# A change to a kernel

A Trainium2 kernel in raw Bass. Each change is traced through the code before it is run; then its result is given, and at the end why.

## The inputs

From the reference program:

~~~python
D_MODEL = 1024
BATCH = 1
SEQ = 256
DEPTH = 2
DEC_BATCH = 8
DEC_SEQ = 4
PAST_LEN = 2048
PAGE_SIZE = 128
N_MIXERS = 2
N_CONV_LAYERS = (DEPTH + N_MIXERS - 1) // N_MIXERS
N_RET_LAYERS = DEPTH // N_MIXERS
CONV_DIM = D_MODEL
CONV_WIDTH = 3
RET_HEADS = 4
RET_DK = D_MODEL // RET_HEADS
RET_DV = 2 * RET_DK
RET_CHUNK = 128
ROPE_BASE = 10000.0
N_MEM = 256
XA_HEADS = 4
XA_DIM = D_MODEL // XA_HEADS
XA_WIDTH = XA_HEADS * XA_DIM
N_GROUPS = 4
EXPERTS_PER_GROUP = 8
N_EXPERTS = N_GROUPS * EXPERTS_PER_GROUP
TOP_K_IN_GROUP = 2
EXPERT_FF = 256
EPS = 1e-6
CONV_MIX_W = 3 * CONV_DIM
CONV_IN = CONV_MIX_W + XA_WIDTH
CONV_OUT_IN = CONV_DIM + XA_WIDTH
RET_MIX_W = 2 * RET_HEADS * RET_DK + 2 * RET_HEADS * RET_DV
RET_IN = RET_MIX_W + XA_WIDTH
RET_OUT_IN = RET_HEADS * RET_DV + XA_WIDTH
kernel_name = 'hybrid_conv_retention_hmoe_step'
_drawn_inputs = setup_inputs
def setup_inputs(seed: int = 0) -> dict:
    key = jax.random.key(seed)
    ks = jax.random.split(key, 24)
    f32 = jnp.float32
    def nrm(k, shape, scale):
        return jax.random.normal(k, shape, f32) * scale
    return {
        'x_prompt': nrm(ks[0], (BATCH, SEQ, D_MODEL), 1.0),
        'x_sample': nrm(ks[1], (DEC_BATCH, DEC_SEQ, D_MODEL), 1.0),
        'state_conv': nrm(ks[2], (N_CONV_LAYERS, DEC_BATCH, CONV_WIDTH - 1, CONV_DIM), 1.0),
        'state_ret': nrm(ks[3], (N_RET_LAYERS, DEC_BATCH, RET_HEADS, RET_DK, RET_DV), 0.25),
        'cache_mem_k': nrm(ks[4], (DEPTH, DEC_BATCH, N_MEM, XA_HEADS, XA_DIM), 1.0),
        'cache_mem_v': nrm(ks[5], (DEPTH, DEC_BATCH, N_MEM, XA_HEADS, XA_DIM), 1.0),
        'mem_prompt': nrm(ks[6], (BATCH, N_MEM, D_MODEL), 1.0),
        'norm_mix': 1.0 + nrm(ks[7], (DEPTH, D_MODEL), 0.02),
        'norm_ffn': 1.0 + nrm(ks[8], (DEPTH, D_MODEL), 0.02),
        'mem_norm': 1.0 + nrm(ks[9], (DEPTH, D_MODEL), 0.02),
        'w_mem_kv': nrm(ks[10], (DEPTH, D_MODEL, 2 * XA_WIDTH), D_MODEL ** -0.5),
        'conv_w_in': nrm(ks[11], (N_CONV_LAYERS, D_MODEL, CONV_IN), D_MODEL ** -0.5),
        'conv_w': nrm(ks[12], (N_CONV_LAYERS, CONV_WIDTH, CONV_DIM), CONV_WIDTH ** -0.5),
        'conv_w_out': nrm(ks[13], (N_CONV_LAYERS, CONV_OUT_IN, D_MODEL), CONV_OUT_IN ** -0.5),
        'ret_w_in': nrm(ks[14], (N_RET_LAYERS, D_MODEL, RET_IN), D_MODEL ** -0.5),
        'ret_gn': 1.0 + nrm(ks[15], (N_RET_LAYERS, RET_HEADS * RET_DV), 0.02),
        'ret_w_out': nrm(ks[16], (N_RET_LAYERS, RET_OUT_IN, D_MODEL), RET_OUT_IN ** -0.5),
        'moe_w_group': nrm(ks[17], (DEPTH, D_MODEL, N_GROUPS), D_MODEL ** -0.5),
        'moe_w_router': nrm(ks[18], (DEPTH, D_MODEL, N_EXPERTS), D_MODEL ** -0.5),
        'moe_w_gate_up': nrm(ks[19], (DEPTH, N_EXPERTS, D_MODEL, 2 * EXPERT_FF), D_MODEL ** -0.5),
        'moe_w_down': nrm(ks[20], (DEPTH, N_EXPERTS, EXPERT_FF, D_MODEL), EXPERT_FF ** -0.5),
        'final_norm': 1.0 + nrm(ks[21], (D_MODEL,), 0.02),
    }
def setup_inputs(seed=0):
    import zlib
    import numpy as np
    out = dict(_drawn_inputs(seed))
    spreads = {}
    factors = {'mem_norm': 2.768, 'ret_gn': 3.099, 'final_norm': 2.752}
    for name, (base, spread) in spreads.items():
        noise = np.random.default_rng([zlib.crc32(name.encode()), seed]).standard_normal(out[name].shape)
        drawn = base * np.exp(spread * noise) if base else spread * noise
        out[name] = __import__('jax').numpy.asarray(drawn.astype(out[name].dtype))
    for name, factor in factors.items():
        out[name] = (out[name] * factor).astype(out[name].dtype)
    return out
~~~

## The kernel

This version passes the check below. Parts that the changes do not touch are left out, as marked.

~~~python
from contextlib import ExitStack
import numpy as np
import concourse.bass as bass
from concourse import mybir
F32 = mybir.dt.float32
I32 = mybir.dt.int32
U32 = mybir.dt.uint32
ALU = mybir.AluOpType
ACT = mybir.ActivationFunctionType
AX = mybir.AxisListType
P = 128
D = 1024
KD = D // P
TP, NB, NS = 256, 8, 4
TD = NB * NS
T = TP + TD
PAST = 2048
NM = 256
H = 4
DV = 512
FF = 256
NE, NG = 32, 4
EPG = NE // NG
EPS = 1e-6
# ... lines 25 to 31 stand in the diff
PACKS = NE // PK
SPILL_PE = {"picked": 1, "turned": 2, "gate_up": 3, "gates_turned": 4, "act_turned": 5, "rows": 6}
SPILL_DVE = {"began": 1, "selected": 2, "gated": 3, "x_out": 7, "xt_out": 9, "gates_out": 10, "silu": 11, "act": 12,
             "actT_out": 13, "rows_out": 15, "added": 23}
STEP_PE, STEP_DVE = 14, 22
FIRST = ((0, 2), (2, 4), (4, 8))
PIECE = (0, 0, 1, 1, 2, 2, 2, 2)
BIG = 3.0e38
BLK = [(0, 128), (128, 128), (256, 32)]
LOGG = [float(np.log1p(-np.exp2(-5.0 - h))) for h in range(H)]
SEQ_A = ([("kv0", c) for c in range(4)] + [("cin", c) for c in range(8)] + [("kc0", c) for c in range(4)]
         + [("vc0", c) for c in range(4)] + [("cout", c) for c in range(4)])
MEMORY_IN = {1: 1, 3: 2, 5: 3}
def pack_sequence(l):
    out = []
    for i in range(PACKS):
        out += [("gu", (l, i, c)) for c in range(4)]
        if l == 0 and i == 0:
            out.append(("kv1", 0))
        if l == 0 and i in MEMORY_IN:
            out.append(("kv1", MEMORY_IN[i]))
        out += [("dn", (l, i, n)) for n in range(2)]
    return out
SEQ_B = ([("rin", 0)]
         + [x for h in range(H) for x in [("rin", 3 * h + c) for c in (1, 2, 3)] + [("st", 2 * h + f) for f in range(2)]]
         + [("rin", 13)]
         + [("kc1", c) for c in range(4)] + [("vc1", c) for c in range(4)] + [("rout", c) for c in range(8)])
SEQ = SEQ_A + pack_sequence(0) + SEQ_B + pack_sequence(1)
EXTRA = {("gu", (0, 1, 1)): 0, ("gu", (0, 1, 2)): 4, ("gu", (1, 1, 1)): 1, ("gu", (1, 1, 2)): 2, ("gu", (1, 1, 3)): 3,
         ("gu", (0, 0, 3)): 5, ("gu", (1, 0, 3)): 6, ("rout", 7): 7,
         ("dn", (1, 2, 1)): 8, ("gu", (1, 3, 0)): 9, ("dn", (0, 2, 1)): 10,
         ("dn", (0, 2, 0)): 11}
LOADED_AHEAD_OF = {("gu", (0, 1, 0)): (("gu", (0, 1, 1)), ("gu", (0, 0, 3))), ("gu", (0, 1, 3)): (("gu", (0, 1, 2)),),
                   ("gu", (0, 3, 0)): (("dn", (0, 2, 1)), ("dn", (0, 2, 0))),
                   ("gu", (1, 0, 0)): (("rout", 7), ("gu", (1, 1, 1))),
                   ("dn", (1, 1, 1)): (("gu", (1, 1, 2)), ("gu", (1, 0, 3)), ("gu", (1, 1, 3))),
                   ("gu", (1, 3, 1)): (("dn", (1, 2, 1)), ("gu", (1, 3, 0)))}
HELD_BEFORE = {("dn", (1, 2, 1)): ("gu", (1, 1, 1)), ("gu", (1, 3, 0)): ("gu", (1, 1, 2)),
               ("dn", (0, 2, 1)): ("gu", (0, 1, 1)), ("dn", (0, 2, 0)): ("gu", (0, 1, 2))}
SPLIT = ("gu", (1, 2, 0))
RING = [name for name in SEQ if name not in EXTRA]
AT = {name: n for n, name in enumerate(RING)}
SPILL_AT = {("dn", (l, PACKS - 1, 1)): l for l in range(2)}
def constant_columns():
    cols = [("ident", P), ("ones", P), ("tri", P), ("cos", T), ("sin", T),
            ("decay", H * 2 * P), ("dmask", TD), ("inner", H * NS), ("tail", 2 * H), ("kvm", 2 * H), ("fold", P),
            ("neghalf", 3), ("thr", PASSES - 1), ("slots", CAP)]
# ... lines 79 to 93 left out
def build(nc, a):
    with ExitStack() as ctx:
# ... lines 96 to 105 left out
        xT_ = sb("xT", KD * T)
        hT_ = sb("hT", KD * T)
        small = sb("small", 64)
        arena = sb("arena", 20992)
        bank = [ctx.enter_context(nc.psum_tensor(f"bank{i}", [P, 512], F32)) for i in range(8)]
        def C(name, rows=P):
            o, w = CC[name]
            return cst[0:rows, o:o + w]
# ... lines 114 to 117 left out
            return arena[:, off:off + n]
        def v3(ap, k):
            return ap.rearrange("p (k t) -> p k t", k=k)
        HM1, KTO, VO, SQO, CATO, PHO, QMO = 0, 2048, 4096, 6144, 8448, 15360, 18688
        xT, hT = v3(xT_[:, :], KD), v3(hT_[:, :], KD)
        hm1 = v3(ar(HM1, KD * NM), KD)
        KT = v3(ar(KTO, 2048), 8)
        V = v3(ar(VO, 2048), 2)
        sq = v3(ar(SQO, KD * T), KD)
        cat = v3(ar(CATO, 24 * T), 24)
        memT = v3(ar(CATO, KD * NM), KD)
        hm0 = v3(ar(CATO + 2048, KD * NM), KD)
        hmu = v3(ar(CATO + 4096, KD * NM), KD)
        qx = v3(ar(PHO, 8 * T), 8)
        qm_ = ar(QMO, 8 * T)
        qm = v3(qm_, 8)
        qm_diag = qm.rearrange("p h (b x) -> p h b x", x=TD + NS)[:, :, :, 0:NS]
        c_sb = [ar(SQO + 288 * i, T) for i in range(2)]
        full = [ar(SQO + 576 + 306 * i, 306) for i in range(2)]
        yc = [ar(SQO + 1188 + 288 * i, T) for i in range(2)]
        stc = v3(ar(PHO + 2304, 128), 8)
        cvp = v3(ar(PHO + 2432, 16), 8)
        cvs = v3(ar(PHO + 2448, 128), 8)
        Pm = [hT_[:, 256 * i:256 * i + 256] for i in range(2)]
        PT = [v3(hT_[:, 512 + 512 * i:1024 + 512 * i], 2) for i in range(2)]
        od = hT_[:, 1536:1792]
        mx, nb_, rs, rr = (small[:, 9 * i:9 * i + 9] for i in range(4))
        qTh, kTh = v3(ar(PHO, 576), 2), v3(ar(PHO + 576, 576), 2)
        vtok = v3(ar(PHO + 2304, 1024), 2)
        s1, on = v3(ar(HM1, 1024), 2), v3(ar(HM1 + 1024, 1024), 2)
        ktail, ST = v3(ar(SQO, 512), 2), ar(SQO + 512, 384)
        rot = ar(SQO + 896, 288)
        dec = CATO + 16 * T
        early = v3(ar(CATO + 2048, KD * T), KD)
        cosr, sinr = ar(SQO + 1184, T), ar(SQO + 1472, T)
        vdec, odec, ocr = ar(dec, 512), ar(dec + 512, 512), ar(dec + 1024, 512)
        kvar = [ar(dec + 1536 + 256 * i, 256) for i in range(2)]
        STd = ar(dec + 2048, TD)
        th = [ar(SQO + 1184 + 288 * i, T) for i in range(2)]
        bn6, mv, gv = small[:, 36:48], small[:, 48:52], small[:, 52:56]
        idle = small[0:1, 62:63]
        nrm = ar(PHO + 2752, 576)
        ms, rstd = nrm[:, 0:288], nrm[:, 288:576]
        ro = [PHO]
        def rt(n, dt=F32):
            x = ar(ro[0], n)
            ro[0] += n
            return x if dt == F32 else x.bitcast(dt)
        rlx = v3(bank[0][:, 0:120], 3)
        rlg, rle = rlx[:, :, 0:NG], rlx[:, :, NG:NG + NE]
        em8, e8 = (v3(rt(24), 3) for _ in range(2))
        ei8 = v3(rt(24, U32), 3)
        g4, lg4 = v3(rt(12), 3), v3(rt(12), 3)
        gmax, gf, ng, ne, gs, es, fr = (rt(3) for _ in range(7))
        pen = v3(rt(12), 3)
        lem = rt(96).rearrange("p (b g e) -> p b g e", b=3, g=NG)
        ef, pe2, idxf = (v3(rt(6), 3) for _ in range(3))
        oh = rt(192).rearrange("p (b k e) -> p b k e", b=3, k=2)
        prod = rt(192).rearrange("p (b k e) -> p b k e", b=3, k=2)
        M, Gm = v3(rt(96), 3), v3(rt(96), 3)
        cmx, cgt, npf = rt(1), rt(PASSES - 1), rt(1)
        rk = v3(rt(3 * NE), 3)
        router = rt(576)
        wr_sb, lpart = router[:, 0:288], router[:, 288:576]
        ms3, rstd3 = rt(3), rt(3)
        npass = small[:, 60:62].bitcast(I32)
        ROUTE = 1728
        assert ro[0] <= PHO + ROUTE and PHO + ROUTE + 3072 <= 20992
        XGO = CATO + 2048 + SLOT
        htok_ = v3(ar(PHO + ROUTE, 2048), 2)
        htok = [htok_[:, b, :] for b in range(2)]
        htok3 = ar(PHO + ROUTE + 2048, 256)
        yo, xg = ar(CATO, 1024), ar(CATO + 1024, 1024)
        onehot = ar(SQO, 3 * P).rearrange("p (b c s) -> p b c s", b=3, c=PK)
        gated = ar(SQO + 384, 3 * P).rearrange("p (b c s) -> p b c s", b=3, c=PK)
        onehot_m, gated_m = v3(ar(SQO, 3 * P), 3), v3(ar(SQO + 384, 3 * P), 3)
        act_, tg = ar(SQO + 768, FF), ar(SQO + 1024, FF)
        actT = v3(ar(SQO + 1280, FF), 2)
        GT = ar(SQO + (KD - 1) * T, T)
        xgT = v3(ar(XGO, 1024), KD)
        xgT_x, xg_x = v3(ar(HM1, 1024), KD), ar(HM1 + 1024, 1024)
        def slot(s):
            return ring[:, s * SLOT:(s + 1) * SLOT]
        def landed(eng, name):
            n = AT[name]
            eng.wait_ge(S(f"landed{n % R}"), 16 * (n // R + 1))
            return slot(n % R)
        def beside(name):
            half, waves = SLOT // 2, CC["cos"][0]
            return {0: (ar(CATO + 2048, half), ar(CATO + 4096, half)),
                    1: (ar(KTO, half), ar(VO, half)),
                    2: (ar(CATO + 2048, half), ar(CATO + 4096, half)),
                    3: (hT_[:, 0:half], ar(HM1, half)),
                    4: (hT_[:, 0:half], ar(VO, half)),
                    5: (ar(CATO, 1024), ar(SQO + 768, 1536), ar(QMO + 1472, 512), ar(KTO + 1024, 1024)),
                    6: (ar(CATO, 1024), ar(SQO + 768, 1536), router[:, 0:512], cst[:, waves:waves + 1024]),
                    7: (ar(HM1, 2048), cst[:, waves:waves + 1024]),
                    8: (ar(KTO, SLOT),), 9: (ar(CATO + 2048, SLOT),), 10: (ar(CATO + 2048, SLOT),),
                    11: (hT_[:, 0:half], ar(VO, half))}[EXTRA[name]]
        def first_half():
            waves = CC["cos"][0]
            return ar(PHO + ROUTE + 2304, 1536), cst[:, waves + 1088:waves + 1600]
        def beside_in(name):
            home, loads = {0: ("cat_home", 2), 10: ("cat_home", 3), 2: ("cat_home", 5), 9: ("cat_home", 6),
                           1: ("memory_home", 2), 8: ("memory_home", 3), 4: ("h_home", 2), 11: ("h_home", 4), 3: ("h_home", 6),
                           5: ("mixed_home", 4), 6: ("mixed_home", 8), 7: ("rout_home", 2)}[EXTRA[name]]
# ... lines 224 to 258 left out
        def _(sp):
# ... lines 260 to 361 left out
        def _(pe):
# ... lines 363 to 401 left out
            def attention(i):
# ... lines 403 to 423 left out
                def turn(q):
# ... lines 425 to 429 left out
                    for mb in range(2):
                        mm = pe.transpose(bank[3 + q % 2][:, mb * P:(mb + 1) * P], Pm[q % 2][:, mb * P:(mb + 1) * P],
                                          C("ident"))
# ... lines 433 to 484 left out
                for dt in range(2):
                    mm = pe.transpose(bank[0][:, dt * P:(dt + 1) * P], od[:, dt * P:(dt + 1) * P], C("ident"))
# ... lines 487 to 510 left out
            def partial_logits(i, k):
# ... lines 512 to 514 left out
                pe.wait_ge(S("scaled"), KD * i + k + 1)
                pe.matmul(bank[6][0:NG + NE, 0:T], wr[:, k, :], hT[:, k, :], start=(k == 0), stop=(k == KD - 2),
                          skip_group_check=True).then_inc(S("partial"), 1)
            def turn_scaled(i, k):
                if k >= 2:
                    pe.wait_ge(S("htok_out"), KD * i + k - 1)
                for b in range(2):
                    mm = pe.transpose(bank[5 + 2 * (k % 2)][:, b * P:(b + 1) * P], hT[:, k, b * P:(b + 1) * P],
                                      C("ident"))
                if k < KD - 2:
                    mm.then_inc(S("h_turned"), 1)
                else:
                    decode_rows(k % 2)
            def decode_rows(half):
                for g in range(4):
                    mm = pe.matmul(bank[5 + 2 * half][32 * g:32 * g + 32, 2 * P:3 * P], hT[:, 2 * g + half, TP:T],
                                   C("ident"), start=True, stop=True, skip_group_check=True)
                mm.then_inc(S("h_turned"), 1)
            def token_sums(k):
                for b in range(2):
                    pe.matmul(bank[1][:, b:b + 1], sq[:, k, b * P:(b + 1) * P], C("ones")[:, 0:1],
                              start=(k == 0 and b == 0), stop=(k == KD - 1), skip_group_check=True)
                for g in range(4):
                    mm = pe.matmul(bank[1][32 * g:32 * g + 32, 2:3], sq[:, k, TP:T], C("ones")[:, 0:1],
                                   start=False, stop=(k == KD - 1), skip_group_check=True)
                return mm
            def partial_sums(i):
                E = NG + NE
                pe.wait_ge(S("squares_added"), 2 * i + 3)
                pe.wait_ge(S("res_add"), KD * i + 5)
                token_sums(0)
                pe.wait_ge(S("partial_out"), i + 1)
                for b, (t0, n) in enumerate(BLK):
                    pe.matmul(bank[0][0:n, 40 * b:40 * b + E], lpart[0:E, t0:t0 + n], C("ident", E)[:, 0:E],
                              start=(b == 0), stop=False, skip_group_check=True)
            def last_sums(i):
                E, k = NG + NE, KD - 1
                wr = v3(wr_sb, KD)
                pe.wait_ge(S("scaled"), KD * i + KD)
                for b, (t0, n) in enumerate(BLK):
                    mm = pe.matmul(bank[0][0:n, 40 * b:40 * b + E], hT[:, k, t0:t0 + n], wr[:, k, :],
                                   start=False, stop=True, skip_group_check=True)
                mm.then_inc(S("logits"), 1)
                pe.wait_ge(S("squared"), KD * NORM[f"ffn{i}"] + KD)
                token_sums(k).then_inc(S("ffn_sums"), 1)
                turn_scaled(i, k)
            def route(i):
# ... lines 562 to 569 stand in the diff
                pe.matmul(ranks[:, 0:2, :], C("tri"), M[:, 0:2, :], start=True, stop=False, skip_group_check=True)
                pe.matmul(ranks[:, 1:3, :], C("ones"), M[:, 0:1, :].to_broadcast([P, 2, NE]), start=False,
                          stop=False, skip_group_check=True)
                pe.matmul(ranks[:, 2, :], C("ones"), M[:, 1, :], start=False, stop=False, skip_group_check=True)
                for g in range(4):
                    pe.matmul(ranks[32 * g:32 * g + 32, 2, :], C("tri", TD)[:, 0:TD], M[0:TD, 2, :], start=False,
                              stop=True, skip_group_check=True)
                pe.matmul(ranks[:, 3, :], C("fold", TD), M[0:TD, 2, :], start=False, stop=True,
                          skip_group_check=True).then_inc(S("ranks"), 1)
                if i == 0:
                    memory_kv(1, 0, (1,))
                else:
                    pe.matmul(bank[3][:, :], C("ident"), xT_[:, 0:512], start=True, stop=True)
            def count_chosen():
                for bb, (t0, n) in enumerate(BLK):
                    mm = pe.matmul(bank[4][:, 0:NE], C("ones", n), M[0:n, bb, :], start=(bb == 0),
                                   stop=(bb == 2), skip_group_check=True)
                mm.then_inc(S("counted"), 1)
            def picked_decode():
                for m in range(4):
                    r = slice(32 * m, 32 * m + 32)
                    pe.matmul(bank[X_BANKS[m]][:, 0:256], onehot_m[r, 2, :], htok3[r, :], start=True, stop=False,
                              skip_group_check=True)
            def picked_prompt(m):
                for b in range(2):
                    mm = pe.matmul(bank[X_BANKS[m]][:, 0:256], onehot_m[:, b, :], htok[b][:, m * 256:(m + 1) * 256],
                                   start=False, stop=(b == 1), skip_group_check=True)
                return mm
            def gate_up_landed(L, i, c):
                name = ("gu", (L, i, c))
                if name in EXTRA:
                    pe.wait_ge(*beside_in(name))
                    return blocks(beside(name))
                if name == SPLIT:
                    pe.wait_ge(S("half_home"), 32)
                    return blocks(first_half() + (landed(pe, name)[:, SLOT // 2:SLOT],))
                return blocks((landed(pe, name),))
            def down_landed(L, i, n):
                name = ("dn", (L, i, n))
                if name in EXTRA:
                    pe.wait_ge(*beside_in(name))
                    return beside(name)
                return (landed(pe, name),)
            def gate_up_chunk(c, w, xt):
                for kk in range(2):
                    k = 2 * c + kk
                    for e in range(PK):
# ... lines 617 to 636 left out
            def turn_gates():
                for b, (t0, n) in enumerate(BLK):
                    mm = pe.transpose(bank[7][:, t0:t0 + n], gated_m[0:n, b, :], C("ident", n)[:, 0:n])
                return mm
            def turn_act():
                for f in range(2):
                    mm = pe.transpose(bank[3][:, f * P:(f + 1) * P], act_[:, f * P:(f + 1) * P], C("ident"))
                return mm
            def turn_picked(n, src):
                for k in range(4):
                    mm = pe.transpose(bank[n][:, k * P:(k + 1) * P], src[:, (4 * n + k) * P:(4 * n + k + 1) * P],
                                      C("ident"))
# ... lines 649 to 651 left out
            def experts(L):
                def pick(i):
                    pe.wait_ge(S("selected"), PACKS * L + i + 1)
                    if i >= 2:
                        pe.wait_ge(S("y_out_a"), PACKS * L + i - 1)
                        pe.wait_ge(S("y_out_d"), PACKS * L + i - 1)
                    picked_decode()
                    for m in range(4):
                        picked_prompt(m).then_inc(S("x_picked"), 1)
                def turn_x(i):
                    for n in range(2):
                        pe.wait_ge(S("xg_out_a"), 2 * PACKS * L + 2 * i + n + 1)
                        pe.wait_ge(S("xg_out_d"), 2 * PACKS * L + 2 * i + n + 1)
                        turn_picked(n, xg).then_inc(S("xg_turned"), 1)
                def combine(i, part=range(KD)):
                    pe.wait_ge(S("gt_out"), PACKS * L + i + 1)
                    for o in part:
                        if o == 0:
                            pe.wait_ge(S("y_out_a"), PACKS * L + i + 1)
                        if o == 0 and i:
                            pe.wait_ge(S("y_added"), KD * PACKS * L + KD * i)
                        if o == 4:
                            pe.wait_ge(S("y_out_d"), PACKS * L + i + 1)
                        if o == 6 and L == 1 and i == PACKS - 1:
                            pe.wait_ge(S("y_out_a"), 2 * PACKS + 1)
                        if o == 1 and i != PACKS - 2:
                            pe.wait_ge(S("actT_out"), PACKS * L + min(i + 2, PACKS))
                        if o >= 3:
                            pe.wait_ge(S("y_added"), KD * PACKS * L + KD * i + o - 2)
                        spread(o, SPREAD[i == PACKS - 2][o % 3]).then_inc(S("spread"), 1)
                def last_quarters():
                    i = PACKS - 1
                    pe.wait_ge(S("last_half"), 16)
                    down_quarter(0, slot(AT[RING[-1]] % R)).then_inc(S("y_sum"), 1)
                    down_quarter(1, landed(pe, RING[-1])).then_inc(S("y_sum"), 1)
                    combine(i, (4, 5))
                    pe.wait_ge(S("squares_added"), 6)
                    final_sums((0,), "squared", KD * NORM["final"])
                    combine(i, (6, 7))
                    final_sums(range(4, KD), "squared", KD * NORM["final"]).then_inc(S("final_sum"), 1)
                pe.wait_ge(S("htok_scaled"), 3 * (L + 1))
                pick(0)
                turn_x(0)
                for i in range(PACKS):
                    if i == PACKS - 1:
                        pe.wait_ge(S(f"npass{L}"), 1)
                        more = pe.value_load(npass[0:1, L:L + 1], min_val=0, max_val=PASSES - 1)
                    pe.wait_ge(S("xt_out_a"), PACKS * L + i + 1)
                    if i >= 2:
                        pe.wait_ge(S("y_added"), KD * PACKS * L + KD * (i - 1))
# ... lines 702 to 709 stand in the diff
                    if i + 1 < PACKS:
                        pick(i + 1)
                    if i == 0:
                        pe.wait_ge(S(f"npass{L}"), 1)
                    if L == 0 and i == 0:
                        memory_kv(1, 1)
                        pe.wait_ge(S("kv1_out"), 1)
                    if L == 0 and i in MEMORY_IN:
                        j = 2 * MEMORY_IN[i]
                        pe.wait_ge(S("kv1_out"), j)
                        memory_kv(1, j)
                        memory_kv(1, j + 1)
                    pe.wait_ge(S("gated"), PACKS * L + i + 1)
                    if i:
                        pe.wait_ge(S("gt_out"), PACKS * L + i)
                    turn_gates().then_inc(S("gt_turned"), 1)
                    if L == 0 and i in MEMORY_IN:
                        pe.wait_ge(S("kv1_out"), 2 * MEMORY_IN[i] + 2)
                    pe.wait_ge(S("act_ready"), PACKS * L + i + 1)
                    turn_act().then_inc(S("act_turned"), 1)
                    if i and i < PACKS - 1:
                        combine(i - 1)
                    if i + 1 < PACKS:
                        turn_x(i + 1)
                    pe.wait_ge(S("actT_out"), PACKS * L + i + 1)
                    for n in range(2):
                        if i == PACKS - 1 and L == 1 and n == 1:
                            last_quarters()
                            break
                        down_half(n, down_landed(L, i, n)).then_inc(S("y_sum"), 1)
                        if i == PACKS - 1:
                            combine(i, range(4 * n, 4 * n + 4))
                with pe.If(more > 0):
                    pe.wait_ge(S("y_added"), KD * PACKS * L + KD * PACKS)
                    with pe.Fori(0, more) as p:
                        with pe.Fori(0, PACKS) as i:
                            it = p * PACKS + i
                            pe.wait_ge(S(f"spill_dve{L}"), it * STEP_DVE + SPILL_DVE["selected"])
                            picked_decode()
                            for m in range(4):
                                mm = picked_prompt(m)
                            mm.then_inc(S(f"spill_pe{L}"), 1)
                            pe.wait_ge(S(f"spill_dve{L}"), it * STEP_DVE + SPILL_DVE["x_out"])
                            turn_picked(0, xg_x)
                            turn_picked(1, xg_x).then_inc(S(f"spill_pe{L}"), 1)
                            pe.wait_ge(S(f"spill_dve{L}"), it * STEP_DVE + SPILL_DVE["xt_out"])
                            for c in range(4):
# ... lines 757 to 871 left out
            def keys_and_scores(h):
# ... lines 873 to 875 left out
                for c in range(2):
                    for dt in range(2):
                        mm = pe.transpose(bank[7][:, (2 * c + dt) * P:(2 * c + dt + 1) * P],
                                          kTh[:, dt, c * P:(c + 1) * P], C("ident"))
# ... lines 880 to 895 left out
                for dt in range(2):
                    for j in range(4):
                        mm = pe.matmul(bank[5][32 * j:32 * j + 32, dt * P:(dt + 1) * P], kTh[:, dt, dec_t],
                                       C("ident"), start=True, stop=True, skip_group_check=True)
# ... lines 900 to 940 left out
            def turn_outputs(h):
                for c in range(2):
                    pe.wait_ge(S("r_normed"), 2 * h + c + 1)
                    for e in range(4):
                        mm = pe.transpose(bank[5 + c][:, e * P:(e + 1) * P], on[:, c, e * P:(e + 1) * P], C("ident"))
# ... lines 946 to 956 left out
            def last_drained(c, o):
# ... lines 958 to 963 left out
                else:
                    if o == 2:
                        pe.wait_ge(S("r_normed"), 9)
                        for e in range(4):
                            mm = pe.transpose(bank[7][:, e * P:(e + 1) * P], on[:, 0, e * P:(e + 1) * P], C("ident"))
# ... lines 969 to 980 left out
        def _(act):
# ... lines 982 to 1001 left out
            def residual_squares(i):
                for k in range(KD):
                    if k:
                        rows_out(i, k - 1)
                    if k == KD - 1:
                        act.wait_ge(S("partial"), (KD - 1) * (i + 1))
                        act.activation(lpart[0:NG + NE, :], bank[6][0:NG + NE, 0:T], ACT.Copy) \
# ... lines 1009 to 1066 left out
            def route(i):
# ... lines 1068 to 1076 left out
                for b in range(3):
                    act.activation(g4[:, b, :], lg4[:, b, :], ACT.Exp, bias=ng[:, b:b + 1],
# ... lines 1079 to 1083 left out
            def experts(L):
                def picked_out(i):
                    for m in (0, 2):
                        act.wait_ge(S("x_picked"), 4 * PACKS * L + 4 * i + m + 1)
                        act.activation(xg[:, m * 256:(m + 1) * 256], bank[X_BANKS[m]][:, 0:256], ACT.Copy) \
                           .then_inc(S("xg_out_a"), 1)
                def turned_out(i):
                    act.wait_ge(S("xg_turned"), 2 * PACKS * L + 2 * i + 1)
                    act.activation(xgT[:, 0:4, :], v3(bank[0][:, :], 4), ACT.Copy).then_inc(S("xt_out_a"), 1)
                picked_out(0)
                turned_out(0)
                for i in range(PACKS):
# ... lines 1096 to 1100 left out
                    if i + 1 < PACKS:
                        picked_out(i + 1)
# ... lines 1103 to 1110 left out
                    if i + 1 < PACKS:
                        turned_out(i + 1)
# ... lines 1113 to 1211 left out
        def _(dve):
# ... lines 1213 to 1280 left out
                    ins = dve.tensor_copy(cat[:, xo:xo + 8, TP:T].rearrange("p (h d) t -> p h d t", d=2)[:, :, dt, :],
                                          bank[0][:, dt * P:(dt + 1) * P].rearrange("p (h t) -> p h t", h=H))
                    if dt == 0:
                        V_(ins)
                ins.then_inc(S("cat_out"), 1)
                dve.wait_ge(S("cat_out"), i + 1)
                dve.wait_ge(S("pv_out"), 4 * i + 4)
                dve.nop().then_inc(S("cat_ready"), 1)
            def residual(i):
                V_(dve.memset(lg4, 0.0))
                for o in range(KD):
                    dve.wait_ge(S("proj"), 8 * i + o + 1)
                    dve.tensor_tensor(xT[:, o, :], xT[:, o, :], bank[1 + o % 4][:, 0:T], ALU.add) \
                       .then_inc(S("res_add"), 1)
                    dve.wait_ge(S("res_add"), 8 * i + o + 1)
                    dve.tensor_scalar(hT[:, o, :], xT[:, o, :], G(f"ffn{i}")[:, o:o + 1], None, ALU.mult) \
                       .then_inc(S("scaled"), 1)
                    add_square(f"ffn{i}", T, o)
            def route(i):
                dve.wait_ge(S("logits"), i + 1)
                V_(dve.tensor_reduce(gmax, rlg, AX.X, ALU.max))
                V_(dve.tensor_tensor(pen, rlg, gmax.unsqueeze(2).to_broadcast([P, 3, NG]), ALU.is_equal))
                V_(dve.scalar_tensor_tensor(out=pen, in0=C("slots")[:, 0:NG].unsqueeze(1).to_broadcast([P, 3, NG]),
                                            scalar=-float(NE + 1), in1=pen, op0=ALU.add, op1=ALU.mult))
                V_(dve.tensor_reduce(gf, pen, AX.X, ALU.min))
                V_(dve.tensor_tensor(pen, pen, gf.unsqueeze(2).to_broadcast([P, 3, NG]), ALU.not_equal))
                V_(dve.scalar_tensor_tensor(out=lem, in0=pen.unsqueeze(3).to_broadcast([P, 3, NG, EPG]), scalar=-BIG,
                                            in1=rle.rearrange("p b (g e) -> p b g e", g=NG),
                                            op0=ALU.mult, op1=ALU.add))
                lemf = lem.rearrange("p b g e -> p b (g e)")
                for b in range(3):
                    dve.max(em8[:, b, :], lemf[:, b, :]).then_inc(S("top"), 1)
                for b in range(3):
                    dve.wait_ge(S("top"), 3 * i + b + 1)
                    ins = dve.max_index(ei8[:, b, :], em8[:, b, :], lemf[:, b, :])
                V_(ins)
                V_(dve.tensor_scalar(ef, ei8[:, :, 0:2], 1.0, None, ALU.add))
                V_(dve.tensor_tensor(oh, C("slots").unsqueeze(1).unsqueeze(1).to_broadcast([P, 3, 2, NE]),
                                     ef.unsqueeze(3).to_broadcast([P, 3, 2, NE]), ALU.is_equal))
                dve.tensor_tensor(M, oh[:, :, 0, :], oh[:, :, 1, :], ALU.add).then_inc(S("chosen"), 1)
                dve.tensor_copy(lg4[:, 0:2, :], rlg[:, 0:2, :])
                dve.tensor_copy(lg4[0:TD, 2, :], rlg[0:TD, 2, :]).then_inc(S("g_logits"), 1)
                dve.wait_ge(S("chosen"), i + 1)
                dve.wait_ge(S("ranks"), i + 1)
                ranks = v3(bank[5][:, 0:4 * NE], 4)
                dve.scalar_tensor_tensor(out=rk[:, 0:2, :], in0=ranks[:, 0:2, :], scalar=1.0, in1=M[:, 0:2, :],
                                         op0=ALU.add, op1=ALU.mult)
# ... lines 1328 to 1339 stand in the diff
                V_(dve.tensor_tensor(fr, pe2[:, :, 0], pe2[:, :, 1], ALU.add))
                V_(dve.tensor_tensor(fr, fr, gs, ALU.mult))
                V_(dve.reciprocal(fr, fr))
                V_(dve.tensor_scalar(fr, fr, 0.5, None, ALU.mult))
                V_(dve.tensor_tensor(pe2, pe2, fr.unsqueeze(2).to_broadcast([P, 3, 2]), ALU.mult))
                for k in range(2):
                    V_(dve.tensor_tensor(prod[:, :, k, :], oh[:, :, k, :],
                                         pe2[:, :, k].unsqueeze(2).to_broadcast([P, 3, NE]), ALU.mult))
                V_(dve.tensor_tensor(Gm, prod[:, :, 0, :], prod[:, :, 1, :], ALU.add))
            def passes_known(i):
                dve.wait_ge(S("counted"), i + 1)
                V_(dve.tensor_reduce(cmx[0:1, :], bank[4][0:1, 0:NE], AX.X, ALU.max))
                V_(dve.tensor_scalar(cgt[0:1, :], C("thr")[0:1, :], cmx[0:1, 0:1], None, ALU.is_lt))
                V_(dve.tensor_reduce(npf[0:1, :], cgt[0:1, :], AX.X, ALU.add))
                dve.tensor_copy(npass[0:1, i:i + 1], npf[0:1, :]).then_inc(S(f"npass{i}"), 1)
            def chosen_slots(e):
                return dve.tensor_tensor(onehot, C("slots").unsqueeze(1).unsqueeze(1).to_broadcast([P, 3, PK, CAP]),
                                         rk[:, :, bass.ds(e, PK)].unsqueeze(3).to_broadcast([P, 3, PK, CAP]),
                                         ALU.is_equal)
            def slot_gates(e):
                return dve.tensor_tensor(gated, onehot,
                                         Gm[:, :, bass.ds(e, PK)].unsqueeze(3).to_broadcast([P, 3, PK, CAP]), ALU.mult)
            def silu_up(done):
                done(dve.scalar_tensor_tensor(out=tg, in0=tg, scalar=1.0, in1=bank[2][:, 0:FF],
                                              op0=ALU.add, op1=ALU.mult))
                return dve.tensor_tensor(act_, tg, bank[2][:, FF:2 * FF], ALU.mult)
            def add_rows(o, b):
                return dve.tensor_tensor(xT[:, o, :], xT[:, o, :], bank[b][:, 0:T], ALU.add)
            def experts(L):
                def select(i):
                    chosen_slots(PK * i).then_inc(S("selected"), 1)
                def gates(i):
                    dve.wait_ge(S("selected"), PACKS * L + i + 1)
                    slot_gates(PK * i).then_inc(S("gated"), 1)
                def picked_out(i):
                    for m in (1, 3):
                        dve.wait_ge(S("x_picked"), 4 * PACKS * L + 4 * i + m + 1)
                        dve.tensor_copy(xg[:, m * 256:(m + 1) * 256], bank[X_BANKS[m]][:, 0:256]).then_inc(S("xg_out_d"), 1)
                def turned_out(i):
                    dve.wait_ge(S("xg_turned"), 2 * PACKS * L + 2 * i + 2)
                    dve.tensor_copy(xgT[:, 4:8, :], v3(bank[1][:, :], 4)).then_inc(S("xt_out_d"), 1)
                def add_pack(i, part=range(KD)):
                    for o in part:
# ... lines 1383 to 1392 stand in the diff
                for i in range(PACKS):
                    if i == PACKS - 1:
                        dve.wait_ge(S(f"npass{L}"), 1)
                        more = dve.value_load(npass[0:1, L:L + 1], min_val=0, max_val=PASSES - 1)
                    if i == PACKS - 1:
                        add_pack(i - 1)
                    dve.wait_ge(S("tanh"), PACKS * L + i + 1)
                    silu_up(lambda ins: V_(ins)).then_inc(S("act_ready"), 1)
                    if i + 1 < PACKS:
                        picked_out(i + 1)
                    dve.wait_ge(S("act_turned"), PACKS * L + i + 1)
                    dve.tensor_copy(actT, v3(bank[3][:, 0:FF], 2)).then_inc(S("actT_out"), 1)
                    if i and i < PACKS - 1:
                        add_pack(i - 1)
                    if i + 1 < PACKS:
                        turned_out(i + 1)
                        dve.wait_ge(S("gt_turned"), PACKS * L + i + 1)
                        gates(i + 1)
                    if i + 2 < PACKS:
                        dve.wait_ge(S("gated"), PACKS * L + i + 2)
                        select(i + 2)
                    if i == PACKS - 1:
                        add_pack(i, range(4))
                    if i == PACKS - 1 and L == 1:
                        for k in range(1, 4):
                            dve.wait_ge(S("squared"), KD * NORM["final"] + k + 1)
                            ins = dve.tensor_tensor(hT[:, 0, :], hT[:, 0, :], hT[:, k, :], ALU.add)
                            if k < 3:
                                V_(ins)
                        ins.then_inc(S("squares_added"), 1)
                    dve.wait_ge(S("y_sum"), 2 * PACKS * L + 2 * i + 2)
                    if i == PACKS - 1 and L == 1:
                        dve.tensor_copy(yo[:, 512:768], bank[6][:, 0:256]).then_inc(S("y_out_d"), 1)
                    else:
                        dve.tensor_copy(yo[:, 512:1024], bank[6][:, :]).then_inc(S("y_out_d"), 1)
                add_pack(PACKS - 1, range(4, KD))
                with dve.If(more > 0):
                    dve.wait_ge(S("y_added"), KD * PACKS * L + KD * PACKS)
                    dve.memset(cmx[0:1, :], 0.0).then_inc(S(f"spill_dve{L}"), 1)
                    with dve.Fori(0, more) as p:
                        dve.tensor_scalar(rk, rk, -float(CAP), None, ALU.add).then_inc(S(f"spill_shift{L}"), 1)
                        with dve.Fori(0, PACKS) as i:
                            it = p * PACKS + i
                            dve.wait_ge(S(f"spill_shift{L}"), p + 1)
                            chosen_slots(i * PK).then_inc(S(f"spill_dve{L}"), 1)
                            dve.wait_ge(S(f"spill_dve{L}"), it * STEP_DVE + SPILL_DVE["selected"])
                            slot_gates(i * PK).then_inc(S(f"spill_dve{L}"), 1)
# ... lines 1440 to 1634 left out
        def _(pool):
# ... lines 1636 to 1686 left out
def constants():
# ... lines 1688 to 1693 left out
    put("ident", np.eye(P))
# ... lines 1695 to 1722 left out
def lay_out(x):
# ... lines 1724 to 1755 left out
    o["wr"] = np.ascontiguousarray(w.reshape(2, KD, P, NG + NE).transpose(0, 2, 1, 3).reshape(2, P, KD * 36))
# ... lines 1757 to 1786 left out
~~~

## The check

Each version is built for the chip and then run in the instruction-level simulator with its race detector on. The run must end, and the outputs must be finite and agree with the reference within bounds. A version can fail by a data race, a semaphore race, a deadlock, NaN or inf, wrong values, a read of memory that it has not written, or a refusal by the build. The simulator fills memory that was never written with NaN and refuses most reads of bytes that still belong to an earlier tile. The race detector takes semaphore waits and drains, with what follows from them, as order. Queue order serves between TensorE's matmuls and transposes, except in the row-tile case below; on another engine it does not order a compute instruction's write after an earlier compute instruction's read, whatever the distance. It also counts as data races, when nothing orders them, two engines on one PSUM bank and 32-partition quadrant, reads included; two matmuls from different row tiles of one tiling mode into one bank and quadrant; and two Pool instructions in which different Q7 cores both read or both write the same 16 partitions, the cores being counted from each operand's start partition. A wait on an engine's compute instruction covers its earlier compute instructions. Most reads of SBUF or PSUM bytes last written under another tensor's name are refused, padding included.

## Change 1, to the kernel above

~~~diff
--- before.py
+++ after.py
@@ -25,7 +25,6 @@
 SLOT = 4096
 R = 7
 SPILL = 6
-FILL = 1
 CAP = 32
 PASSES = -(-T // CAP)
 PK = 4
@@ -562,8 +561,7 @@
                 if i == 0:
                     memory_kv(1, 0, (0,))
                 else:
-                    for _ in range(FILL):
-                        pe.matmul(bank[3][:, :], C("ident"), xT_[:, 0:512], start=True, stop=True)
+                    pe.matmul(bank[3][:, 0:256], C("ident"), xT_[:, 0:256], start=True, stop=True)
                 pe.wait_ge(S("htok_out"), KD * (i + 1))
                 pe.wait_ge(S("chosen"), i + 1)
                 ranks = v3(bank[5][:, 0:4 * NE], 4)
@@ -702,8 +700,8 @@
                     for c in range(4):
                         if c == 2:
                             pe.wait_ge(S("xt_out_d"), PACKS * L + i + 1)
-                        if c == 3 and i == PACKS - 1:
-                            combine(i - 1)
+                        if c >= 2 and i == PACKS - 1:
+                            combine(i - 1, range(5 * (c - 2), 5 + 3 * (c - 2)))
                         gate_up_chunk(c, gate_up_landed(L, i, c), xgT).then_inc(S("gu_sum"), 1)
                     if i == 0:
                         count_chosen()
@@ -1328,12 +1326,13 @@
                 V_(dve.tensor_copy(M[:, 2, :], ranks[:, 3, :]))
                 V_(dve.scalar_tensor_tensor(out=rk[:, 2, :], in0=ranks[:, 2, :], scalar=1.0, in1=M[:, 2, :],
                                             op0=ALU.add, op1=ALU.mult))
-            def gates_known(i):
+            def maxima_known(i):
                 dve.wait_ge(S("rstd_tok"), i + 1)
                 dve.scalar_tensor_tensor(out=ng, in0=gmax, scalar=-1.0, in1=rstd3, op0=ALU.mult, op1=ALU.mult) \
                    .then_inc(S("gate_maxima"), 1)
                 dve.scalar_tensor_tensor(out=ne, in0=em8[:, :, 0], scalar=-1.0, in1=rstd3, op0=ALU.mult, op1=ALU.mult) \
                    .then_inc(S("gate_maxima"), 1)
+            def gates_known(i):
                 dve.wait_ge(S("gate_exps"), 6 * i + 6)
                 V_(dve.reciprocal(es, es))
                 V_(dve.tensor_tensor(pe2, e8[:, :, 0:2], es.unsqueeze(2).to_broadcast([P, 3, 2]), ALU.mult))
@@ -1383,10 +1382,11 @@
                         dve.wait_ge(S("spread"), KD * PACKS * L + KD * i + o + 1)
                         add_rows(o, SPREAD[i == PACKS - 2][o % 3]).then_inc(S("y_added"), 1)
                 select(0)
+                maxima_known(L)
+                picked_out(0)
+                turned_out(0)
                 gates_known(L)
                 gates(0)
-                picked_out(0)
-                turned_out(0)
                 dve.wait_ge(S("gated"), PACKS * L + 1)
                 select(1)
                 passes_known(L)
~~~

### Trace

1. Hunks in order.
 - `FILL` is removed.
 - PE `route`, i=1: the filler matmul into `bank[3]` shrinks from 512 to 256 columns, reading `xT_[:, 0:256]`.
 - PE `experts`, last pack: `combine(i-1)` moves from before chunk 3 to parts before chunks 2 and 3. It touches the spread banks, `spread`, `y_added`.
 - DVE: `gates_known` is split. `maxima_known` keeps `ng`, `ne`, `gate_maxima`; the rest keeps `es`, `pe2`, `fr`, `prod`, `Gm`.
 - DVE `experts`: `picked_out(0)` and `turned_out(0)` now run before `gates_known(L)` and `gates(0)`. Touched: `xg`, `xgT`, the router scratch, `xg_out_d`, `xt_out_d`, `gated`.

2. `FILL` and the filler. The only printed use of `FILL` was the replaced loop; other uses would be in lines left out. The new operands are [128,128] stationary and [128,256] moving, with 256 fp32 columns of one bank. The shape is legal, and the accessed bytes are a subset of those before. Nothing here fails.

3. Does the split combine cover eight rows? At c=2, `range(0, 5)`; at c=3, `range(5, 8)`. Together 0..7, once each, in order. `more` and the other waits do not depend on the split.

4. Can the earlier part block PE for ever? With i=PACKS-1=7, `combine(6, ...)` waits for `gt_out` 8L+7, `y_out_a`/`y_out_d` 8L+7 and, for o=0,3,4, `y_added` 64L+48, 64L+49 and 64L+50. DVE runs `add_pack(i - 1)` before its `tanh` wait of pack 7, so it adds rows as `spread` rises, without needing chunk 2. DVE issued `turned_out(7)` and `y_out_d` in trip 6. No printed cycle appears. The table `SPREAD` is left out. If it uses bank 1, the `xt_out_d` wait stands ahead of the combine at c=2, so the evacuation of bank 1 is already covered.

5. Does the DVE reorder deadlock? `maxima_known` raises `gate_maxima` before `picked_out(0)`, so ACT can compute its exponentials and reach its own `picked_out(0)`. PE `pick(0)` needs `selected`, raised by `select(0)`, and `htok_scaled`, whose producer is left out. PE `turn_x(0)` needs both `xg_out` counts, then feeds `turned_out(0)`. `gated` is waited for by DVE itself before `select(1)` and its later selects, and by PE at `turn_gates`, after `pick(1)`. No printed edge leads back to `gates_known`.

6. Do the buffers moved ahead of `gates_known` share bytes with its inputs? `XGO = CATO + 2048 + SLOT` = 8448+2048+4096 = 14592. `xgT` takes 1024 columns: 14592..15615. The router scratch starts at `ro = [PHO]`, 15360. Thus xgT columns 768..1023, its k=6 and k=7, are scratch offsets 0..255.

7. Scratch offsets by the `rt` calls: `em8` 0..23, `e8` 24..47, `ei8` 48..71, `g4` 72..83, `lg4` 84..95, then seven of 3 from 96: `gs` 108..110, `es` 111..113, `fr` 114..116; `pen` 117..128, `lem` 129..224, `ef` 225..230, `pe2` 231..236, `idxf` 237..242, `oh` from 243. So `e8`, `gs`, `es`, `fr`, `pe2` and the first 13 columns of `oh` all lie under xgT.

8. `turned_out(0)` executes `dve.tensor_copy(xgT[:, 4:8, :], v3(bank[1][:, :], 4))`, writing all of those. Formerly `gates_known` and `gates(0)` had consumed them first. Now `V_(dve.reciprocal(es, es))` inverts xgT k=6, slots 111..113, and `pe2` multiplies xgT values in place of exponentials. ACT's earlier writes are ordered before the copy: its later `xg_out_a` leads to `xg_turned`. The values are therefore destroyed deterministically.

9. Is the write-back ordered against PE? `xt_out_d` is raised by the copy. PE waits for it at `if c == 2`, then chunk 3, `k = 2 * c + kk` = 6, 7, is passed `xgT`. DVE meanwhile writes `es`, `pe2` and `fr` into k=6 after raising that semaphore. At L=0, i=0, DVE waits only for `gate_exps`, already met by ACT program order and not connected to chunk 3. PE has no wait on `gated` until `turn_gates`, after chunk 3. SBUF reads by PE and writes by DVE are on separate engines, which the Trainium skill's architecture overview says run in parallel unless a semaphore orders them. Nothing orders this pair: a data race on every schedule.

10. Values as well: `e8` block 0 reads k=6 slots 24 and 25, expert 0's late slots. If those are empty, both are 0, `fr` becomes 0, its reciprocal infinite, and 0 times that NaN. With 576 choices over 32 experts, 18 on average, this is likely but data-dependent. Otherwise the gates are simply wrong.

11. Ranking: the unordered DVE writes to xgT k=6 against PE's chunk 3 reads are certain, in the first pack of layer 0. NaN from the overwritten `e8`/`es` is likely and close in time; wrong gates follow otherwise. Forecast: the race detector stops it.

Verdict before the run: it fails with a data race (chance of passing: 3 in 100).

### Result

The version produced NaN or inf.

~~~text
NonfiniteError: arena has 128 nonfinite elements, 33.33333333333333%
~~~

## Why change 1 failed

Another version passed the same check. Against the failing version:

~~~diff
--- before.py
+++ after.py
@@ -164,13 +164,14 @@
             return x if dt == F32 else x.bitcast(dt)
         rlx = v3(bank[0][:, 0:120], 3)
         rlg, rle = rlx[:, :, 0:NG], rlx[:, :, NG:NG + NE]
+        lem = rt(96).rearrange("p (b g e) -> p b g e", b=3, g=NG)
+        ei8 = v3(rt(24, U32), 3)
+        pen, g4, lg4 = (v3(rt(12), 3) for _ in range(3))
+        ef = v3(rt(6), 3)
+        ro[0] = PHO + 256
         em8, e8 = (v3(rt(24), 3) for _ in range(2))
-        ei8 = v3(rt(24, U32), 3)
-        g4, lg4 = v3(rt(12), 3), v3(rt(12), 3)
         gmax, gf, ng, ne, gs, es, fr = (rt(3) for _ in range(7))
-        pen = v3(rt(12), 3)
-        lem = rt(96).rearrange("p (b g e) -> p b g e", b=3, g=NG)
-        ef, pe2, idxf = (v3(rt(6), 3) for _ in range(3))
+        pe2 = v3(rt(6), 3)
         oh = rt(192).rearrange("p (b k e) -> p b k e", b=3, k=2)
         prod = rt(192).rearrange("p (b k e) -> p b k e", b=3, k=2)
         M, Gm = v3(rt(96), 3), v3(rt(96), 3)
~~~

`xgT` starts at `XGO = CATO + 2048 + SLOT` = 14592 and holds 1024 columns, up to 15615. The router scratch starts at `PHO` = 15360, so `xgT` k=6 and k=7 lie on scratch offsets 0..255. These include `e8` (24..47), `es` (111..113), `fr` (114..116) and `pe2` (231..236).

The change runs `turned_out(0)` before `gates_known(L)`. Its copy into `xgT[:, 4:8, :]` replaces the exponentials and their sums before `reciprocal(es, es)` and the `pe2` product after it read them. A slot with no token is a zero column, whose reciprocal is infinite on all 128 partitions. The message's 128 of 384 elements is one column of a [128, 3] operand, which fits the read of `fr` after its reciprocal; `es` is read next through a broadcast to [P, 3, 2]. The likely source is `fr` for block 0, from `e8` on expert 0's slots 24 and 25. The message does not name it.

In the passing kernel before the change, `gates_known(L)` and `gates(0)` preceded `turned_out(0)`.

The repair sets `ro[0] = PHO + 256` and places `em8`, `e8`, the seven small tiles, `pe2` and `oh` beyond `xgT`. Underneath it leaves 162 columns of `lem`, `ei8`, `pen`, `g4`, `lg4` and `ef`, already used by then. This cures the fault. By the code's own addresses, a chip would also lose the gate inputs (not run).

The trace in hindsight. Steps 6 to 8 found the overlap and the destroyed inputs. Step 11 made the ranking error: it put the race first because its writes were "certain", without placing the two events in time. The corrupted `dve.reciprocal(es, es)` follows the copy and the `gate_exps` wait, which step 9 itself called already met. PE still had chunk 2 to run before chunk 3 read k=6. A non-finite result at the reciprocal could therefore stop the run before the second access of that race.

Step 10 counted `e8` correctly but did not apply the empty-slot test to `es`. Offsets 111..113 in k=6 are expert 3's slots 15..17, close to the average of 18 tokens that the step gave, and `es` is inverted before `fr`.

Step 9 also misplaced one tile: `pe2`, at offsets 231..236, lies in k=7 (columns 103..108), not in k=6; chunk 3 reads both, so its conclusion does not change. On the printed lines, step 9's pair is still unordered in the failing code. The message does not report it, and the repair removes it because `es`, `fr` and `pe2` no longer share bytes with `xgT`.

To carry over. When a copy is moved ahead of the code that consumes scratch under its destination, add up the offsets and find the first instruction to read the overwritten bytes. If it is a reciprocal and the copied data can hold zero columns, weigh NaN or inf ahead of a race whose second access comes later.
